# A change to a kernel

A Trainium2 kernel in raw Bass for eight cores. Each change is traced through the code before it is run; then its result is given, and at the end why.

## The inputs

From the reference program:

~~~python
D_MODEL = 1024
BATCH = 8
SEQ = 2048
DEPTH = 1
DEC_BATCH = 16
DEC_SEQ = 32
CHUNK = 64
D_MIX = D_MODEL
D_CONV = D_MIX // 2
CONV_WIDTH = 31
CONV_BUF = CONV_WIDTH - 1
D_HGRN = D_MIX - D_CONV
HGRN_HEADS = 4
HGRN_DK = D_HGRN // HGRN_HEADS
HGRN_DV = D_HGRN // HGRN_HEADS
D_IN = 2 * D_CONV + 4 * D_HGRN
SPLITS = (D_CONV, 2 * D_CONV, 2 * D_CONV + D_HGRN, 2 * D_CONV + 2 * D_HGRN, 2 * D_CONV + 3 * D_HGRN)
N_MEM = 256
MEM_HEADS = 4
MEM_HEAD_DIM = D_MODEL // MEM_HEADS
D_FF = 2816
EPS = 1e-6
def setup_inputs(seed: int = 0) -> dict:
    key = jax.random.key(seed)
    ks = iter(jax.random.split(key, 40))
    def nrm(shape, scale):
        return jax.random.normal(next(ks), shape, jnp.float32) * scale
    def gain(shape):
        return 1.0 + nrm(shape, 0.02)
    return {
        'x_prompt': nrm((BATCH, SEQ, D_MODEL), 1.0),
        'x_sample': nrm((DEC_BATCH, DEC_SEQ, D_MODEL), 1.0),
        'mem_prompt': nrm((BATCH, N_MEM, D_MODEL), 1.0),
        'state_conv': nrm((DEPTH, DEC_BATCH, CONV_BUF, D_CONV), 0.5),
        'state_hgrn': nrm((DEPTH, DEC_BATCH, HGRN_HEADS, HGRN_DK, HGRN_DV), 0.5),
        'cache_mem_k': nrm((DEPTH, DEC_BATCH, N_MEM, MEM_HEADS, MEM_HEAD_DIM), 1.0),
        'cache_mem_v': nrm((DEPTH, DEC_BATCH, N_MEM, MEM_HEADS, MEM_HEAD_DIM), 1.0),
        'ffn1_norm': gain((DEPTH, D_MODEL)),
        'ffn1_w_gate': nrm((DEPTH, D_MODEL, D_FF), D_MODEL ** -0.5),
        'ffn1_w_up': nrm((DEPTH, D_MODEL, D_FF), D_MODEL ** -0.5),
        'ffn1_w_down': nrm((DEPTH, D_FF, D_MODEL), D_FF ** -0.5),
        'mix_norm': gain((DEPTH, D_MODEL)),
        'w_in': nrm((DEPTH, D_MODEL, D_IN), D_MODEL ** -0.5),
        'conv_dw': nrm((DEPTH, CONV_WIDTH, D_CONV), CONV_WIDTH ** -0.5),
        'conv_dw_b': nrm((DEPTH, D_CONV), 0.02),
        'conv_ln_g': gain((DEPTH, D_CONV)),
        'conv_ln_b': nrm((DEPTH, D_CONV), 0.02),
        'hgrn_lb': nrm((DEPTH + 1, D_HGRN), 0.1),
        'hgrn_norm': gain((DEPTH, HGRN_HEADS, HGRN_DV)),
        'w_out': nrm((DEPTH, D_MIX, D_MODEL), D_MIX ** -0.5),
        'mem_norm': gain((DEPTH, D_MODEL)),
        'mem_wk': nrm((DEPTH, D_MODEL, D_MODEL), D_MODEL ** -0.5),
        'mem_wv': nrm((DEPTH, D_MODEL, D_MODEL), D_MODEL ** -0.5),
        'xattn_norm': gain((DEPTH, D_MODEL)),
        'xattn_wq': nrm((DEPTH, D_MODEL, D_MODEL), D_MODEL ** -0.5),
        'xattn_wo': nrm((DEPTH, D_MODEL, D_MODEL), D_MODEL ** -0.5),
        'ffn2_norm': gain((DEPTH, D_MODEL)),
        'ffn2_w_gate': nrm((DEPTH, D_MODEL, D_FF), D_MODEL ** -0.5),
        'ffn2_w_up': nrm((DEPTH, D_MODEL, D_FF), D_MODEL ** -0.5),
        'ffn2_w_down': nrm((DEPTH, D_FF, D_MODEL), D_FF ** -0.5),
        'final_norm': gain((D_MODEL,)),
    }
~~~

## The kernel

This version passes the check below. Parts that the changes do not touch are left out, as marked.

~~~python
import numpy as np
from contextlib import ExitStack
import concourse.bass as bass
import concourse.mybir as mybir
from concourse.bass_utils import run_bass_kernel_spmd
F32 = mybir.dt.float32
BF16 = mybir.dt.bfloat16
AF = mybir.ActivationFunctionType
ALU = mybir.AluOpType
AX = mybir.AxisListType
D = 1024
KC = 8
# ... lines 13 to 31 left out
    def wait_ge(self, sem, v):
        if v > self.had.get(sem.name, 0):
            self.had[sem.name] = v
            self.e.wait_ge(sem, v)
def rows_of(t):
    return 128 if t < 16 else 64
def build_nc():
# ... lines 39 to 75 left out
    with ExitStack() as st:
# ... lines 77 to 100 left out
        gn = sb("gn", [128, 4], F32)
        egl = [sb(f"egl{i}", [128, 4, 8], F32) for i in range(2)]
        def at(off, name, shape, dt):
            with ExitStack() as ph:
                if off:
                    ph.enter_context(nc.sbuf_tensor("fill_" + name, [128, off // 2], BF16))
                return ph.enter_context(nc.sbuf_tensor("sb_" + name, list(shape), dt))
        XN0 = [0, 8192, 16384, 24576, 30720]
        W0G, W0U, W0D = 33792, 41984, 50176
        W1G, W1U, W1D = 58368, 66560, 74752
        SGO, HTO, TO = 82944, 87040, 95232
        TL = 130048
        def ffn_place(tag, xn, wg, wu, wd, sgo, hto):
            return ([at(xn[b], f"xnT{b}_{tag}", [128, KC, FB[b][1]], BF16) for b in range(5)],
                    [at(wg[s], f"wg{s}_{tag}", [128, KC, 512], BF16) for s in range(2)],
                    [at(wu[s], f"wu{s}_{tag}", [128, KC, 512], BF16) for s in range(2)],
                    [at(wd[s], f"wd{s}_{tag}", [128, 4, D], BF16) for s in range(2)],
                    [at(sgo + 2048 * i, f"sg{i}_{tag}", [128, 512], F32) for i in range(2)],
                    [at(hto + 4096 * i, f"hT{i}_{tag}", [128, 4, 512], BF16) for i in range(2)])
        ffn_mem = [ffn_place("f1", XN0, (W0G, W1G), (W0U, W1U), (W0D, W1D), SGO, HTO),
                   ffn_place("f2", [8192, 0, 16384, 24576, 30720], (33792, 107520), (41984, 115712), (82944, 66560), 95232, 99328)]
        yb = [at(50176 + 4096 * i, f"yb{i}", [128, D], F32) for i in range(4)]
        memt = at(TO, "memt", [128, 2, D], F32)
        kvo = [at(TO + 2048 * i, f"kvo{i}", [128, 512], F32) for i in range(2)]
        ktst = at(TO + 4096, "ktst", [128, KC, NMEM], BF16)
        mnT = at(TO + 8192, "mnT", [128, KC, NMEM], BF16)
        wkv = at(TO + 12288, "wkv", [128, KC, D], BF16)
        kb = at(TO + 28672, "kb", [128, 2, D], BF16)
# ... lines 129 to 135 stand in the diff
        clb = at(TL + 1344, "clb", [128, 4], F32)
        winc = [at(W0G, "wincv", [128, KC, 512], BF16), at(W0U, "wincg", [128, KC, 512], BF16)]
        xgC = [at(8192 * i, f"xgC{i}", [128, KC, 512], BF16) for i in range(2)]
        xgS = at(94208, "xgS", [128, KC, 64], BF16)
        ymc = at(16384, "ymc", [128, 4, T], BF16)
        acc = at(W0D, "acc", [128, 4, 512], F32)
        ubuf = [at(58368 + 4352 * i, f"ubuf{i}", [128, 16, 136], BF16) for i in range(2)]
        ustg0 = at(67072, "ustg", [128, 4, 4, 128], BF16)
        ustg = [ustg0] + [xres[:, t, :].bitcast(BF16).rearrange("p (c f n) -> p c f n", c=4, f=4) for t in (7, 11)]
        USTG = [0, 1, 0, 2]
        yh = at(71168, "yh", [128, 4, 512], BF16)
        tnc = [at(75264 + 2048 * i, f"tnc{i}", [128, 512], F32) for i in range(2)]
        cbB = at(79360, "cbB", [128, 512], F32)
        ubufS = at(81408, "ubufS", [128, 16, 32], BF16)
        ustgS = at(82944, "ustgS", [128, 4, 4, 16, 2], BF16)
        uext = at(83968, "uext", [128, 4, 30], F32)
        uextS = at(84448, "uextS", [128, 4, 2, 30], F32)
        hist = [at(85408 + 2048 * i, f"hist{i}", [32, 512], F32) for i in range(2)]
        cvo = at(89504, "cvo", [30, 512], F32)
        win = [xres[:, 2 * i:2 * i + 2, :].rearrange("p a b -> p (a b)").bitcast(BF16).rearrange("p (k f) -> p k f", k=KC)
               for i in (0, 1, 2, 3)]
        wout = xres[:, 8:12, :].rearrange("p a b -> p (a b)").bitcast(BF16).rearrange("p (c f) -> p c f", c=KC)
        qk0 = xres[:, 12:14, :].rearrange("p a b -> p (a b)").bitcast(BF16)
        qd = [qk0[:, 0:2048].rearrange("p (h n) -> p h n", h=4), at(50176, "qd1", [128, 4, 512], BF16)]
        kd = [qk0[:, 2048:4096].rearrange("p (h n) -> p h n", h=4), at(54272, "kd1", [128, 4, 512], BF16)]
        xr = [xres[:, 14 + i, :] for i in range(3)]
        xgH = [at(8192 * i, f"xgH{i}", [128, KC, 512], BF16) for i in range(2)]
        fgt = [at(33792 + 2048 * i, f"fgt{i}", [128, 512], F32) for i in range(2)]
# ... lines 164 to 183 left out
        tri64 = at(TL, "tri64", [128, 128], F32)
        tri32 = at(TL + 512, "tri32", [64, 64], F32)
# ... lines 186 to 196 left out
        mx = at(TL + 1024, "mx", [128, 8], F32)
        nmx = at(TL + 1056, "nmx", [128, 8], F32)
        rsum = at(TL + 1088, "rsum", [128, 8], F32)
        rrec = at(TL + 1120, "rrec", [128, 8], F32)
# ... lines 201 to 228 left out
        s_cvu = sem("s_cvu"); s_acc = sem("s_acc"); s_bs = sem("s_bs"); s_bg = sem("s_bg"); s_lr = sem("s_lr")
# ... lines 230 to 442 left out
        def pool(e):
# ... lines 444 to 508 left out
                if i == 0:
                    ffn_group(0, v1, 5)
            win_v = w_in.rearrange("(k p) f -> p k f", p=128)
            w.wait_ge(s_pu, U[25])
            e.dma_start(out=winc[0][:], in_=win_v[:, :, 0:512]).then_inc(l_winc, 16)
            e.dma_start(out=winc[1][:], in_=win_v[:, :, 512:1024]).then_inc(l_winc, 16)
            rstds(NBMIX, 0, 8)
            w.wait_ge(s_pd, XA)
            for i in range(2):
                e.memset(hist[i][:], 0.0).then_inc(s_hz, 1)
            e.memset(ubuf[0][:, :, 0:8], 0.0).then_inc(s_halo, 1)
            def win_load(part, b):
                e.dma_start(out=win[part], in_=win_v[:, :, 1024 + part * 512:1536 + part * 512]).then_inc(l_win[part], 16)
            def ln_root(b, rows):
                w.wait_ge(s_bg, 4 * b + 4)
                e.tensor_scalar(out=lrs[0:rows, :], in0=bag[0:rows, :, 1], scalar1=EPS, scalar2=None, op0=ALU.add).then_inc(s_lr, 1)
                w.wait_ge(s_lr, 2 * b + 1)
                e.tensor_tensor(out=lrs[0:rows, :], in0=lrs[0:rows, :], in1=mhalf[0:rows, :], op=ALU.pow).then_inc(s_lr, 1)
            def halo(b):
                w.wait_ge(l_ub[(b - 1) % 2], 256 * ((b - 1) // 2 + 1))
                if b >= 2:
                    w.wait_ge(s_cvu, 4 * (b - 1))
                e.tensor_copy(out=ubuf[b % 2][:, :, 0:8], in_=ubuf[(b - 1) % 2][:, :, 128:136]).then_inc(s_halo, 1)
            w.wait_ge(t_x1[0], 16)
            win_load(0, 0)
            win_load(1, 0)
            rstds(NBMIX, 8, 12)
            halo(1)
            w.wait_ge(t_x1[1], 16)
# ... lines 538 to 552 stand in the diff
                if h >= 2:
                    w.wait_ge(l_ub[1], 512)
                e.tensor_scalar(out=wout[:, 4 + h, :], in0=xr[h % 3], scalar1=gn[:, h:h + 1], scalar2=None, op0=ALU.mult).then_inc(s_wog, 1)
            fold(0)
            fold(1)
            def egl_copy(i):
                b, h = i // 4, i % 4
                w.wait_ge(s_eg, i + 1)
                if b >= 2:
                    w.wait_ge(s_S, 8 * (b - 1))
                if i < 16:
                    e.tensor_copy(out=egl[b % 2][:, h, :],
                                  in_=eg[:, :].rearrange("p (c j) -> p c j", j=64)[:, :, 63]).then_inc(s_egl, 1)
                else:
                    e.tensor_copy(out=egl[0][:, :, 0:2],
                                  in_=eg[:, 0:256].rearrange("p (h c j) -> p h c j", h=4, j=32)[:, :, :, 31]).then_inc(s_egl, 1)
            def o_root(t):
                rows = rows_of(t)
                w.wait_ge(s_osq, t + 1)
                e.tensor_scalar(out=rso[t % 2][0:rows, :], in0=osum[t % 2][0:rows, :], scalar1=EPS, scalar2=None, op0=ALU.add).then_inc(s_rso, 1)
                w.wait_ge(s_rso, 2 * t + 1)
                e.tensor_tensor(out=rso[t % 2][0:rows, :], in0=rso[t % 2][0:rows, :], in1=mhalf[0:rows, :], op=ALU.pow).then_inc(s_rso, 1)
# ... lines 575 to 584 stand in the diff
            w.wait_ge(s_yT, 17)
            w.wait_ge(s_acc, 20)
            w.wait_ge(s_cue, 8)
            e.memset(Sst[:], 0.0).then_inc(s_hz, 1)
            e.memset(Sb[0][:], 0.0).then_inc(s_hz, 1)
            for u in range(-3, 17):
                if u >= 0:
                    o_root(u)
                if u + 5 <= 16:
                    egl_copy(u + 5)
                if u in (12, 13):
                    rstds(NBATT, 2 * (u - 12), 2 * (u - 12) + 2)
                if u == 16:
                    rstds(NBATT, 4, 8)
            w.wait_ge(s_yy, 17)
            w.wait_ge(s_o, 17)
            for i in range(2):
                e.dma_start(out=Vt[1 + i][:], in_=cv_in[i].rearrange("(t p) d -> p t d", p=128)).then_inc(l_cvs, 16)
            v2 = ffn_views(w2g, w2u, w2d)
            rstds(NBATT, 8, 17)
            w.wait_ge(s_grp, made("aq", 31))
            ffn_first(1, v2, 0)
            ffn_first(1, v2, 1)
            w.wait_ge(t_S, 48)
            w.wait_ge(s_ares, 2)
            ffn_first(1, v2, 2)
            rstds(NBF2, 0, 4)
            w.wait_ge(s_ares, 34)
            ffn_group(1, v2, 1)
            rstds(NBF2, 4, NT)
            for gi in range(2, 6):
                ffn_group(1, v2, gi)
            rstds(NBFIN, 0, NT)
        def pe(e):
            w = Waits(e)
            def norm_T(n, rows=128):
                w.wait_ge(s_idb, 1)
                w.wait_ge(s_xn, n + 1)
# ... lines 623 to 757 left out
            def y_T(b, cc):
                w.wait_ge(s_yh, 4 * b + 4)
                w.wait_ge(s_ymc, 4 * b + cc)
                w.wait_ge(s_hc, 2)
                for p in range(4):
                    mm = e.matmul(B7[:, :].rearrange("q (n f) -> q f n", f=4)[:, p, :], lhsT=yh[:, p, cc * 128:(cc + 1) * 128], rhs=idb[:],
                                  start=True, stop=True)
                mm.then_inc(s_yT, 1)
# ... lines 766 to 800 left out
            def conv_unit(b, j):
                k = 4 * b + j
                bank = (B5, B6)[k % 2]
                w.wait_ge(s_xa, XA)
                if k >= 2:
                    w.wait_ge(s_acc, k - 1)
                w.wait_ge(s_toep, 16)
                if b < 4:
                    w.wait_ge(l_ub[b % 2], 256 * (b // 2 + 1))
                    w.wait_ge(s_halo, b + 1)
                else:
                    w.wait_ge(l_ubS, 256)
                rows = 128 if b < 4 else 16
                for q in range(4):
                    cb = 4 * j + q
                    for s in (1, 2, 3, 4, 5, 6, 7, 8, 0):
                        lhs = ubuf[b % 2][:, cb, s:s + 128] if b < 4 else ubufS[:, cb, 2 * s:2 * s + 16]
                        if s > 0:
                            mm = e.matmul(bank[0:rows, q * 128:(q + 1) * 128], lhsT=lhs,
                                          rhs=toep[:, cb, 4 * s - 2:4 * s + 2, :].rearrange("p a b -> p (a b)"),
                                          start=(s == 1), stop=False)
                        else:
                            mm = e.matmul(bank[0:rows, q * 128:q * 128 + 64], lhsT=lhs,
                                          rhs=toep[:, cb, 0:2, :].rearrange("p a b -> p (a b)"), start=False, stop=True)
                mm.then_inc(s_cvu, 1)
            def conv_out(k):
                w.wait_ge(s_tn, 20)
                w.wait_ge(s_cvo, k)
                w.wait_ge(s_cue, 4 if k == 0 else 8)
                w.wait_ge(l_idf, 16)
                for cc in range(4):
                    src = uext[:, cc, :] if k == 0 else uextS[:, cc, k - 1, :]
                    mm = e.transpose(out=B4[0:30, cc * 128:(cc + 1) * 128], in_=src, identity=idf[:])
                mm.then_inc(s_cop, 1)
            def conv():
                for b in range(3):
                    pairs(b, range(4))
                    if b >= 2:
                        y_T(b - 2, 0)
                    if b >= 1:
                        for j in range(4):
                            conv_unit(b - 1, j)
                            if b >= 2 and j < 3:
                                y_T(b - 2, j + 1)
# ... lines 845 to 876 left out
            def h_tokens(kind, part, t):
                b = t // 4
                rows = rows_of(t)
                bank = group_bank(kind, t)
                w.wait_ge(l_win[part], 16)
                if b < 4:
                    w.wait_ge(l_xg[b % 2], 16 * (b // 2 + 1))
                for k in range(KC):
                    lhs = xgH[b % 2][:, k, (t % 4) * 128:(t % 4) * 128 + 128] if b < 4 else xgS[:, k, :]
                    mm = e.matmul(bank[0:rows, :], lhsT=lhs, rhs=win[part][:, k, :], start=(k == 0), stop=(k == KC - 1))
                mm.then_inc(s_grp, 1)
            def h_head(kind, part, i):
                b, h = i // 4, i % 4
                bank = group_bank(kind, i)
                w.wait_ge(l_win[part], 16)
                if b < 4:
                    w.wait_ge(l_xg[b % 2], 16 * (b // 2 + 1))
                    for k in range(KC):
                        mm = e.matmul(bank[:, :], lhsT=win[part][:, k, h * 128:(h + 1) * 128], rhs=xgH[b % 2][:, k, :],
                                      start=(k == 0), stop=(k == KC - 1))
                else:
                    w.wait_ge(s_xTc, NBMIX + NT)
                    for hh in range(4):
                        for k in range(KC):
                            mm = e.matmul(bank[:, hh * 64:(hh + 1) * 64], lhsT=win[part][:, k, hh * 128:(hh + 1) * 128],
                                          rhs=xgS[:, k, :], start=(k == 0), stop=(k == KC - 1))
                mm.then_inc(s_grp, 1)
# ... lines 904 to 911 left out
            def h_scores(t):
                b, lo, rows = t // 4, (t % 4) * 128, rows_of(t)
                w.wait_ge(s_qd, heads_done(b))
                w.wait_ge(s_acc, 20)
# ... lines 916 to 983 left out
            def h_slot(u):
                t = u + 1
                i = u + 7
                tile = 0 <= t <= 16
                aq = list(AQS.get(u, ()))
                if tile:
                    k_T(t)
                    h_scores(t)
                if 0 <= u + 3 <= 16:
                    h_tokens("v", 2, u + 3)
                if tile and aq:
                    attn_q(0, aq.pop(0))
                if tile:
                    h_state(t, 0)
                if 0 <= u + 3 <= 16:
                    h_tokens("g", 3, u + 3)
                if tile and aq:
                    attn_q(0, aq.pop(0))
                if tile:
                    h_state(t, 1)
                if u >= 0:
                    h_yT(u, 36 if u <= 12 else 38 if u == 13 else 40)
                if i <= 16:
                    h_head("q", 0, i)
                    h_head("f", 1, i)
                for c in aq:
                    attn_q(0, c)
                if tile:
                    h_o(t)
                if u == 16:
                    w.wait_ge(s_hTc, 17)
                    norm_T(NBATT + 4)
                if u >= 0:
                    h_out(u, 0)
                    if u in (12, 13):
                        norm_T(NBATT + 2 * (u - 12))
                    if u == 16:
                        norm_T(NBATT + 5)
                    h_out(u, 1)
                    if u in (12, 13):
                        norm_T(NBATT + 2 * (u - 12) + 1)
# ... lines 1025 to 1103 left out
                    if 0 <= a <= 16:
                        w.wait_ge(s_PTc, a + 1)
                    norm_T(nn[0], 64 if nn[0] == NBATT + 16 else 128)
                if a >= 1 and len(qq) == 0:
                    attn_o(a - 1, 1)
                if 0 <= a <= 16:
                    p_v(a)
                if a >= 1 and len(qq) > 0:
                    attn_o(a - 1, 1)
                if len(nn) > 1:
                    norm_T(nn[1])
            norms_before = {}
            total = 42
            for a in range(-1, 18):
                norms_before[a] = total
                total += len(ANORM.get(a, [])) + (1 if 11 <= a <= 14 else 0)
            ffn(0)
            conv()
            pairs(3, range(4))
            y_T(1, 0)
            pairs(4, (0, 1))
            conv_unit(2, 0)
            y_T(1, 1)
            pairs(4, (2, 3))
            y_T(1, 2)
            h_slot(-7)
            y_T(1, 3)
            conv_unit(2, 1)
            conv_unit(2, 2)
# ... lines 1133 to 1155 stand in the diff
            for a in range(-1, 18):
                a_slot(a)
            w.wait_ge(s_ares, 34)
            w.wait_ge(s_ex, 68)
            w.wait_ge(s_oT, 34)
            ffn(1)
        def act(e):
            w = Waits(e)
            def square(n, t):
                rows = rows_of(t)
                w.wait_ge(s_sq, n)
                e.activation(out=sqj[0:rows, :], in_=xres[0:rows, t, :], func=AF.Square, scale=1.0 / 32.0,
                             accum_out=ss[0:rows, t:t + 1]).then_inc(s_sq, 1)
            def norm_copy(n, dst, rows=128):
                w.wait_ge(s_xT, n + 1)
                e.copy(out=dst, in_=BF[:, 0:1024].rearrange("p (k t) -> p k t", k=KC)[:, :, 0:rows]).then_inc(s_xTc, 1)
            def xT_slice(xnT, t):
                b = [b for b in range(5) if t in FT[b]][0]
                lo = (t - FT[b][0]) * 128
                return xnT[b][:, :, lo:lo + rows_of(t)]
            def kv_evict(s):
                w.wait_ge(s_kvd, s + 1)
                if s < 8:
                    mt, dh = (s % 4) // 2, s % 2
                    w.wait_ge(t_kvo[s % 2], 16 * (s // 2))
                    if s == 4:
                        w.wait_ge(t_kv, 16)
                    e.copy(out=kvo[s % 2][:], in_=B0[:, :])
# ... lines 1184 to 1271 left out
            def ymc_out(b, cc):
                w.wait_ge(s_yT, 4 * b + cc + 1)
                w.wait_ge(l_sm, 64)
                e.activation(out=ymc[:, cc, 512 * b:512 * b + 512], in_=B7[:, :], func=AF.Silu,
                             bias=clb[:, cc:cc + 1], scale=clg[:, cc:cc + 1]).then_inc(s_ymc, 1)
# ... lines 1277 to 1281 left out
            def conv_slot(b):
# ... lines 1283 to 1295 left out
                if b == 2:
                    for cc in range(4):
                        ymc_out(0, cc)
            def cvo_copy(k):
                w.wait_ge(s_cop, k + 1)
                w.wait_ge(t_cvo, 16 * k)
                w.wait_ge(s_hp, 1)
                e.activation(out=cvo[:], in_=B4[0:30, :], func=AF.Copy, scale=0.5).then_inc(s_cvo, 1)
# ... lines 1304 to 1309 left out
            def h_slot(u):
# ... lines 1311 to 1318 left out
                    e.copy(out=kdT[t % 2][0:rows, :], in_=B4b[0:rows, 0:512]).then_inc(s_kTc, 1)
                if 0 <= i6 <= 16:
                    n = head_cols(i6)
                    w.wait_ge(s_f, i6 + 1)
                    w.wait_ge(s_kd, i6 - 1)
                    e.activation(out=gc[i6 % 2][:, 0:n], in_=fgt[i6 % 2][:, 0:n], func=AF.Ln).then_inc(s_lf, 1)
                if 0 <= i5 <= 16:
                    n = head_cols(i5)
                    w.wait_ge(s_gc, i5 + 1)
                    w.wait_ge(s_egl, i5)
                    w.wait_ge(s_qd, i5)
                    e.activation(out=eg[:, 0:n], in_=gc[i5 % 2][:, 0:n], func=AF.Exp).then_inc(s_eg, 1)
                    w.wait_ge(s_eg, i5 + 1)
                    e.activation(out=gc[i5 % 2][:, 0:n], in_=gc[i5 % 2][:, 0:n], func=AF.Exp, scale=-1.0).then_inc(s_egn, 1)
                if aq and t <= 16:
                    q_copy(0, aq.pop(0))
                if 0 <= u + 3 <= 16:
                    v, rows = u + 3, rows_of(u + 3)
                    vb = GBANK[GPOS[("v", v)] % 3]
                    w.wait_ge(s_grp, made("v", v))
                    if v >= 4:
                        w.wait_ge(s_o, v - 3)
                        w.wait_ge(s_P, 2 * (v - 3))
                    e.copy(out=vtm[v % 4][0:rows, :], in_=vb[0:rows, :]).then_inc(s_vc, 1)
                if 9 <= u and t <= 15:
                    state_copy(t, 0)
                if 0 <= u + 3 <= 16:
                    gbk = GBANK[GPOS[("g", v)] % 3]
                    w.wait_ge(s_grp, made("g", v))
# ... lines 1348 to 1353 stand in the diff
                    state_copy(t, 0)
                if 0 <= i7 <= 16:
                    n = head_cols(i7)
                    qb = GBANK[GPOS[("q", i7)] % 3]
                    w.wait_ge(s_grp, made("q", i7))
                    w.wait_ge(s_qd, i7 - 1)
                    e.activation(out=qs[i7 % 2][:, 0:n], in_=qb[:, 0:n], func=AF.Silu).then_inc(s_qs, 1)
                if 0 <= t <= 15:
                    state_copy(t, 1)
                if 0 <= i7 <= 16:
                    fb = GBANK[GPOS[("f", i7)] % 3]
                    w.wait_ge(s_grp, made("f", i7))
                    w.wait_ge(s_kd, i7 - 1)
                    e.activation(out=fgt[i7 % 2][:, 0:n], in_=fb[:, 0:n], func=AF.Tanh, scale=0.5).then_inc(s_tf, 1)
                for c in aq:
                    q_copy(0, c)
                if 0 <= t <= 16:
                    rows = rows_of(t)
                    w.wait_ge(s_o, t + 1)
                    if t >= 2:
                        w.wait_ge(s_yy, t - 1)
                    for h in range(4):
                        a = e.activation(out=ojk[0:rows, h * 128:(h + 1) * 128], in_=B7[0:rows, h * 128:(h + 1) * 128], func=AF.Square,
                                         scale=float(128 ** -0.5), accum_out=osum[t % 2][0:rows, h:h + 1])
                    a.then_inc(s_osq, 1)
                if u == 11:
                    w.wait_ge(l_x2[0], 16)
                    for x in (0, 1):
                        square(NBATT + x, x)
# ... lines 1383 to 1442 left out
                    q_copy(*qc)
                if len(nn) > 0:
                    attn_copy(nn[0])
                if 11 <= a <= 14:
                    norm_copy(NBF2 + a - 11, ffn_mem[1][0][0][:, :, (a - 11) * 128:(a - 10) * 128])
                if len(nn) > 1:
                    attn_copy(nn[1])
                for t in ANORM.get(a + 1, []):
                    if a + 1 >= 0:
                        w.wait_ge(l_x2[t // 4 if t < 14 else 3], 16)
                        w.wait_ge(s_res, 34)
                        square(NBATT + t, t)
                if 10 <= a <= 13:
                    w.wait_ge(s_ares, 2 * (a - 10) + 2)
                    square(NBF2 + a - 10, a - 10)
            ffn(0)
            for b in range(4):
                conv_slot(b)
            w.wait_ge(s_lb, 1)
            e.activation(out=th[:], in_=lbd[:], func=AF.Tanh, scale=0.5).then_inc(s_lb, 1)
            ymc_out(1, 0)
            tanh_gate(4, 0)
            tanh_gate(4, 1)
            ymc_out(1, 1)
            tanh_gate(4, 2)
            tanh_gate(4, 3)
            ymc_out(1, 2)
            h_slot(-7)
# ... lines 1471 to 1488 stand in the diff
            for a in range(-1, 18):
                a_slot(a)
            ffn(1)
        def dve(e):
            w = Waits(e)
            def norm_scale(n, t, gains):
                rows = rows_of(t)
                w.wait_ge(s_rs, n + 1)
                w.wait_ge(l_gb, 16 * gains)
                w.wait_ge(s_xT, n - 1)
                e.scalar_tensor_tensor(out=xnb[n % 2][0:rows, :], in0=xres[0:rows, t, :], scalar=rstd[0:rows, t:t + 1], in1=gb[0:rows, :],
                                       op0=ALU.mult, op1=ALU.mult).then_inc(s_xn, 1)
            def toep_build(cb):
                w.wait_ge(l_wl, 32)
                w.wait_ge(s_kvd, 8)
                if not 6 <= cb <= 12:
                    w.wait_ge(s_kvd, 14)
                    w.wait_ge(t_kv, 64)
                    w.wait_ge(t_kvo[0], 64)
                    w.wait_ge(t_kvo[1], 64)
                e.tensor_tensor(out=toep[:, cb, :, :], in0=wl[:, cb, :].unsqueeze(2).to_broadcast([128, 34, 32]),
                                in1=sel[:, :].unsqueeze(1).to_broadcast([128, 34, 32]), op=ALU.mult).then_inc(s_toep, 1)
            def ffn(p):
                xnT, wgs, wus, wds, sg, hT = ffn_mem[p]
                nb = (NBF1, NBF2)[p]
                gains = (1, 5)[p]
                def scale(t):
                    if p == 0:
# ... lines 1517 to 1599 left out
                    if b == 2:
                        w.wait_ge(l_ub[0], 256)
                    if b == 3:
                        w.wait_ge(t_x1[2], 16)
                        w.wait_ge(s_xn, NBMIX + 12)
                    if b == 3:
                        e.scalar_tensor_tensor(out=uext[:, cc, :], in0=tn[:, 482:512], scalar=1.0, in1=bank[:, 482:512],
                                               op0=ALU.add, op1=ALU.mult).then_inc(s_cue, 1)
                    e.scalar_tensor_tensor(out=ustg[USTG[b]][:, cc, :, :],
                                           in0=tn[:, :].rearrange("p (n f) -> p f n", f=4), scalar=1.0,
                                           in1=bank[:, :].rearrange("p (n f) -> p f n", f=4), op0=ALU.add, op1=ALU.mult).then_inc(s_cu, 1)
                else:
                    e.scalar_tensor_tensor(out=uextS[:, cc, :, :], in0=tn[:, 0:64].rearrange("p (s j) -> p s j", s=2)[:, :, 2:32], scalar=1.0,
                                           in1=bank[:, 0:64].rearrange("p (s j) -> p s j", s=2)[:, :, 2:32],
                                           op0=ALU.add, op1=ALU.mult).then_inc(s_cue, 1)
                    for s in range(2):
                        a = e.scalar_tensor_tensor(out=ustgS[:, cc, :, 8:16, s].rearrange("p f n -> p n f"),
                                                   in0=tn[:, s * 32:(s + 1) * 32].rearrange("p (n f) -> p n f", f=4), scalar=1.0,
                                                   in1=bank[:, s * 32:(s + 1) * 32].rearrange("p (n f) -> p n f", f=4),
                                                   op0=ALU.add, op1=ALU.mult)
                    a.then_inc(s_cu, 1)
            def conv_evict(b, j):
                k = 4 * b + j
                rows = 128 if b < 4 else 16
                bank = (B5, B6)[k % 2]
                w.wait_ge(l_ch, 48)
                w.wait_ge(s_cvu, k + 1)
                w.wait_ge(s_yh, 4 * b)
                e.tensor_tensor(out=acc[0:rows, :, j * 128:(j + 1) * 128].rearrange("p f (q c) -> p q f c", q=4),
# ... lines 1629 to 1644 stand in the diff
                w.wait_ge(s_bg, 4 * b + 4)
                w.wait_ge(s_yT, 4 * b)
                for p in range(4):
                    e.tensor_scalar(out=yh[0:rows, p, :], in0=acc[0:rows, p, :], scalar1=bag[0:rows, p, 0:1], scalar2=lrs[0:rows, p:p + 1],
                                    op0=ALU.subtract, op1=ALU.mult).then_inc(s_yh, 1)
            def conv_slot(b):
                if b == 0:
                    mix_scale(4)
                if b >= 2:
                    ln_stats(b - 2)
                glu(b, 0)
                mix_scale(4 * b + 5)
                if b >= 2:
                    ln_scale(b - 2)
                glu(b, 1)
                mix_scale(4 * b + 6)
                glu(b, 2)
                mix_scale(4 * b + 7)
                glu(b, 3)
                mix_scale(4 * b + 8)
                if 1 <= b < 3:
                    for j in range(4):
                        conv_evict(b - 1, j)
            def hist_in():
                w.wait_ge(s_hp, 1)
                for i in range(2):
                    e.tensor_scalar(out=ustgS[:, :, :, 0:8, i],
                                    in0=B7[:, i * 128:(i + 1) * 128].rearrange("p (c m f) -> p c f m", c=4, f=4),
                                    scalar1=2.0, scalar2=None, op0=ALU.mult).then_inc(s_hc, 1)
# ... lines 1674 to 1754 left out
                    return x[:, h, :] if b < 4 else x[:, :, 0:64]
                def cols(x):
                    return x[:, :] if b < 4 else x[:, 0:256].rearrange("p (h n) -> p h n", h=4)
                w.wait_ge(s_qs, i + 1)
                w.wait_ge(s_eg, i + 1)
                if b >= 2:
                    w.wait_ge(s_o, 4 * (b - 1))
                    w.wait_ge(s_AT, 4 * (b - 1))
                e.tensor_tensor(out=heads(qd[b % 2]), in0=cols(qs[i % 2]), in1=cols(eg), op=ALU.mult).then_inc(s_qd, 1)
                w.wait_ge(s_egn, i + 1)
                w.wait_ge(s_f, i + 1)
                if b >= 2:
                    w.wait_ge(s_kT, 4 * (b - 1))
                e.scalar_tensor_tensor(out=heads(kd[b % 2]), in0=cols(fgt[i % 2]), scalar=1.0, in1=cols(gc[i % 2]),
                                       op0=ALU.subtract, op1=ALU.mult).then_inc(s_kd, 1)
            def h_slot(u):
                t = u + 1
                if u >= 1:
                    h_res(u - 1, 0)
                if 0 <= t <= 16:
                    h_mask(t)
                if u >= 0:
                    h_y(u)
                if u >= 1:
                    h_res(u - 1, 1)
                if 0 <= t <= 16:
                    h_state(t, 0)
                if 0 <= u + 5 <= 16:
# ... lines 1783 to 1788 stand in the diff
                    h_state(t, 1)
                if 0 <= u + 7 <= 16:
                    h_f(u + 7)
                if u in (12, 13):
                    attn_scale(2 * (u - 12))
                    attn_scale(2 * (u - 12) + 1)
                if u == 16:
                    attn_scale(4)
                    attn_scale(5)
            def attn_scale(t):
                w.wait_ge(l_x2[t // 4 if t < 14 else 3], 16)
                if t >= 14:
                    w.wait_ge(s_res, 34)
                norm_scale(NBATT + t, t, 4)
            def maxima(a):
                rows = rows_of(a)
                m0 = 4 * (a % 2)
                if a >= 2:
                    w.wait_ge(s_nmx, a - 1)
                    w.wait_ge(s_ex, 4 * (a - 1))
                for hb in range(2):
                    w.wait_ge(s_sc, 2 * a + hb + 1)
                    e.tensor_reduce(out=mx[0:rows, m0 + 2 * hb:m0 + 2 * hb + 2],
                                    in_=(B4, B5)[hb][0:rows, :].rearrange("p (a b) -> p a b", a=2),
                                    axis=AX.X, op=ALU.max).then_inc(s_mx, 1)
                w.wait_ge(s_mx, 2 * a + 2)
                e.tensor_scalar(out=nmx[0:rows, m0:m0 + 4], in0=mx[0:rows, m0:m0 + 4], scalar1=-1.0 / 16.0, scalar2=None,
                                op0=ALU.mult).then_inc(s_nmx, 1)
# ... lines 1817 to 1852 left out
                    norm_scale(NBF2 + a - 11, a - 11, 5)
                if a >= 1:
                    attn_res(a - 1, 0)
                if a + 1 <= 16:
                    normalize(a + 1)
                if len(nn) > 1:
                    attn_scale(nn[1])
                if 0 <= a <= 16:
                    o_copy(a, 0)
                    o_copy(a, 1)
            w.wait_ge(l_idf, 16)
            e.tensor_copy(out=idb[:], in_=idf[:]).then_inc(s_idb, 1)
            ffn(0)
            conv_slot(0)
            hist_in()
            lower_bound()
            conv_slot(1)
            for b in (2, 3):
                conv_slot(b)
            f_consts()
            glu(4, 0)
            glu(4, 1)
            conv_evict(2, 0)
            glu(4, 2)
            glu(4, 3)
            h_slot(-7)
            conv_evict(2, 1)
            conv_evict(2, 2)
            h_slot(-6)
# ... lines 1882 to 1898 stand in the diff
                a_slot(a)
            attn_res(16, 1)
            ffn(1)
        with nc.Block() as block:
            block.tensor(pe)
            block.scalar(act)
            block.vector(dve)
            block.gpsimd(pool)
            block.sync(sp)
    return nc
def _consts():
    ident = np.eye(128, dtype=np.float32)
    s = np.arange(128)[:, None]
    t = np.arange(128)[None, :]
    tri64 = ((s // 64 == t // 64) & (s <= t)).astype(np.float32)
    s2 = np.arange(64)[:, None]
    t2 = np.arange(64)[None, :]
    tri32 = ((s2 // 32 == t2 // 32) & (s2 <= t2)).astype(np.float32)
    rst64 = np.ones((128, 512), np.float32)
    rst64[:, ::64] = 0.0
    rst32 = np.ones((128, 64), np.float32)
    rst32[:, ::32] = 0.0
    sel = np.zeros((128, 32), np.float32)
    sel[np.arange(128), np.arange(128) % 32] = 0.5
    return dict(ident=ident, tri64=-tri64, tri32=-tri32, rst64=rst64, rst32=rst32, sel=sel)
def _fm4(v):
    return np.ascontiguousarray(np.asarray(v, np.float32).reshape(4, 128).T)
def _taps(cw):
    cw = np.asarray(cw, np.float32)
# ... lines 1928 to 1980 left out
~~~

## The check

Each version is built for the chip and then run in the instruction-level simulator with its race detector on. The run must end, and the outputs must be finite and agree with the reference within bounds. A version can fail by a data race, a semaphore race, a deadlock, NaN or inf, wrong values, a read of memory that it has not written, or a refusal by the build. The simulator fills memory that was never written with NaN and refuses most reads of bytes that still belong to an earlier tile.

## Change 1, to the kernel above

~~~diff
--- before.py
+++ after.py
@@ -129,7 +129,7 @@
         toep = at(TO, "toep", [128, 16, 34, 32], BF16)
         wl = at(TL, "wl", [128, 16, 34], BF16)
         sel = at(TL + 1088, "sel", [128, 32], BF16)
-        bst = at(TL + 1152, "bst", [128, 4, 6], F32)
+        bst = at(92160, "bst", [128, 4, 4, 6], F32)
         bag = at(TL + 1248, "bag", [128, 4, 2], F32)
         lrs = at(TL + 1280, "lrs", [128, 4], F32)
         clg = at(TL + 1312, "clg", [128, 4], F32)
@@ -538,15 +538,15 @@
             w.wait_ge(s_xn, NBMIX + 8)
             win_load(2, 1)
             rstds(NBMIX, 12, 16)
+            ln_root(0, 128)
             halo(2)
             win_load(3, 1)
-            ln_root(0, 128)
             w.wait_ge(t_x1[2], 16)
             w.wait_ge(s_xn, NBMIX + 12)
             e.dma_start(out=wout[:, 0:4, :], in_=w_out[0:512, :].rearrange("(c p) d -> p c d", p=128)).then_inc(l_wout, 16)
             rstds(NBMIX, 16, 17)
+            ln_root(1, 128)
             halo(3)
-            ln_root(1, 128)
             w.wait_ge(l_sm, 64)
             def fold(h):
                 w.wait_ge(l_wog[h % 3], 16 * (h // 3 + 1))
@@ -575,10 +575,10 @@
             fold(2)
             ln_root(2, 128)
             egl_copy(0)
+            egl_copy(1)
             ln_root(3, 128)
+            ln_root(4, 16)
             fold(3)
-            egl_copy(1)
-            ln_root(4, 16)
             w.wait_ge(s_cvu, 20)
             e.dma_start(out=wq[:], in_=wq_d.rearrange("(k p) f -> p k f", p=128)).then_inc(l_wq, 16)
             e.dma_start(out=wo[:], in_=wo_d.rearrange("(k p) f -> p k f", p=128)).then_inc(l_wo, 16)
@@ -1133,23 +1133,34 @@
             h_slot(-6)
             conv_unit(2, 3)
             h_slot(-5)
-            for j in range(4):
-                conv_unit(3, j)
-                y_T(2, j)
+            conv_unit(3, 0)
+            conv_unit(3, 1)
             h_slot(-4)
+            y_T(2, 0)
+            conv_unit(3, 2)
+            y_T(2, 1)
+            conv_unit(3, 3)
+            y_T(2, 2)
+            h_tokens("v", 2, 0)
+            h_tokens("g", 3, 0)
+            y_T(2, 3)
+            h_head("q", 0, 4)
+            h_head("f", 1, 4)
             conv_unit(4, 0)
+            conv_unit(4, 1)
             y_T(3, 0)
-            conv_unit(4, 1)
+            conv_unit(4, 2)
             y_T(3, 1)
-            conv_unit(4, 2)
+            conv_unit(4, 3)
+            y_T(3, 2)
             conv_out(0)
-            y_T(3, 2)
-            conv_unit(4, 3)
+            h_tokens("v", 2, 1)
+            h_tokens("g", 3, 1)
             y_T(3, 3)
-            h_slot(-3)
+            conv_out(1)
+            h_head("q", 0, 5)
+            h_head("f", 1, 5)
             y_T_sample()
-            conv_out(1)
-            h_slot(-2)
             conv_out(2)
             for u in range(-1, 17):
                 h_slot(u)
@@ -1348,6 +1359,11 @@
                     if v >= 4:
                         w.wait_ge(s_yy, v - 3)
                     e.activation(out=sgh[v % 4][0:rows, :], in_=gbk[0:rows, :], func=AF.Silu).then_inc(s_gt, 1)
+                if u == -3:
+                    ymc_out(2, 3)
+                if u == -2:
+                    ymc_out(3, 3)
+                    cvo_copy(1)
                 if aq and t <= 16:
                     q_copy(0, aq.pop(0))
                 if 0 <= t <= 15 and u < 9:
@@ -1471,18 +1487,17 @@
             ymc_out(1, 3)
             h_slot(-6)
             h_slot(-5)
-            for cc in range(4):
-                ymc_out(2, cc)
             h_slot(-4)
+            ymc_out(2, 0)
+            ymc_out(2, 1)
+            ymc_out(2, 2)
+            h_slot(-3)
             ymc_out(3, 0)
             ymc_out(3, 1)
+            ymc_out(3, 2)
             cvo_copy(0)
-            ymc_out(3, 2)
-            ymc_out(3, 3)
-            h_slot(-3)
+            h_slot(-2)
             ymc_sample()
-            cvo_copy(1)
-            h_slot(-2)
             cvo_copy(2)
             for u in range(-1, 17):
                 h_slot(u)
@@ -1629,16 +1644,21 @@
                                 in0=bank[0:rows, :].rearrange("p (q f c) -> p q f c", q=4, f=4),
                                 in1=cbB[0:rows, j * 128:(j + 1) * 128].rearrange("p (q c) -> p q c", q=4).unsqueeze(2).to_broadcast([rows, 4, 4, 32]),
                                 op=ALU.add).then_inc(s_acc, 1)
+                if j > 0:
+                    ln_part(b, j - 1)
+            def ln_part(b, j):
+                rows = 128 if b < 4 else 16
+                w.wait_ge(s_acc, 4 * b + j + 1)
+                w.wait_ge(s_bg, 4 * b)
+                for p in range(4):
+                    e.bn_stats(out=bst[0:rows, p, j, :], in_=acc[0:rows, p, j * 128:(j + 1) * 128]).then_inc(s_bs, 1)
             def ln_stats(b):
                 rows = 128 if b < 4 else 16
-                w.wait_ge(s_acc, 4 * b + 4)
-                w.wait_ge(s_bg, 4 * b)
-                for p in range(4):
-                    e.bn_stats(out=bst[0:rows, p, :], in_=acc[0:rows, p, :]).then_inc(s_bs, 1)
-                w.wait_ge(s_bs, 4 * b + 4)
+                ln_part(b, 3)
+                w.wait_ge(s_bs, 16 * b + 16)
                 w.wait_ge(s_yh, 4 * b)
                 for p in range(4):
-                    e.bn_aggr(out=bag[0:rows, p, :], in_=bst[0:rows, p, :]).then_inc(s_bg, 1)
+                    e.bn_aggr(out=bag[0:rows, p, :], in_=bst[0:rows, p, :, :].rearrange("t a b -> t (a b)")).then_inc(s_bg, 1)
             def ln_scale(b):
                 rows = 128 if b < 4 else 16
                 w.wait_ge(s_lr, 2 * b + 2)
@@ -1783,6 +1803,8 @@
                     h_qkd(u + 5)
                 if 0 <= u + 6 <= 16:
                     h_scan(u + 6)
+                if u in (-5, -3, -2):
+                    ln_scale({-5: 2, -3: 3, -2: 4}[u])
                 if u >= 0:
                     h_yTc(u)
                 if 0 <= t <= 16:
@@ -1882,17 +1904,16 @@
             conv_evict(2, 3)
             ln_stats(2)
             h_slot(-5)
-            ln_scale(2)
-            for j in range(4):
-                conv_evict(3, j)
+            conv_evict(3, 0)
+            conv_evict(3, 1)
+            h_slot(-4)
+            conv_evict(3, 2)
+            conv_evict(3, 3)
             ln_stats(3)
-            h_slot(-4)
-            ln_scale(3)
+            h_slot(-3)
             for j in range(4):
                 conv_evict(4, j)
             ln_stats(4)
-            h_slot(-3)
-            ln_scale(4)
             for u in range(-2, 17):
                 h_slot(u)
             for a in range(-1, 18):
~~~

### Trace

1. The diff, hunk by hunk.
 - `bst` moves from `TL + 1152` to 92160 and becomes [128, 4, 4, 6] F32, 384 bytes.
 - Pool: `ln_root(0)` moves ahead of `halo(2)`, and `ln_root(1)` ahead of `halo(3)` (s_lr, s_halo, `lrs`).
 - Pool: `egl_copy(1)` moves ahead of `ln_root(3)`, and `ln_root(4)` ahead of `fold(3)` (s_egl, s_lr, s_wog).
 - PE: `h_slot(-3)` and `h_slot(-2)` are spelled out and interleaved with conv_unit, y_T and conv_out (B4 to B7, s_cvu, s_yT, s_cop, s_grp).
 - ACT: `ymc_out(2, 3)`, `ymc_out(3, 3)` and `cvo_copy(1)` go inside h_slot, and the rest is reordered (s_ymc, s_cvo).
 - DVE: bn_stats is split per j in `ln_part`; s_bs now reaches 16 per block, and bn_aggr takes 24 values.
 - DVE: `ln_scale(2)`, `(3)` and `(4)` go inside h_slot at u = -5, -3 and -2, after `h_scan`.
 - DVE: conv_evict and ln_stats are redistributed around the slots.

2. `bst` placement. The new range is 92160 to 92544. `cvo` ends at 89504 + 2048 = 91552, and `xgS` starts at 94208, so the printed conv buffers leave it free. FFN 1's `hT1` covers 91136 to 95232, but the first conv_evict follows s_cvu, and conv_unit waits `s_xa, XA`. Lines 164 to 183 hold further buffers that are not printed, so an overlap there cannot be decided.

3. Split statistics. Is the s_bs count right? For b = 0, `conv_evict(0, 1..3)` calls parts 0, 1 and 2, and `ln_stats(0)` calls part 3. That is 4 × 4 = 16 increments, matching the wait for `16 * b + 16`. For b = 4 the total is 80, also matching. Part j reads `acc[.., j * 128:(j + 1) * 128]` after `s_acc >= 4 * b + j + 1`, exactly the columns conv_evict j wrote. Overwriting `bst` waits `s_bg >= 4 * b`, so the previous bn_aggr has finished. Each partition row of 24 values is contiguous, four groups of 6 over equal counts of 128. The wait and the shape agree.

4. `acc` reuse. conv_evict(3, 0) waits `s_yh >= 12`, supplied by `ln_scale(2)` in the earlier DVE slot -5. conv_evict(4, 0) waits `s_yh >= 16`, supplied by `ln_scale(3)` in slot -3, which is issued before it. Neither of these waits blocks the queue on its own later work.

5. Early Pool moves. Does `ln_root(0)` ahead of `halo(2)` close a cycle? It waits `s_bg >= 4`, from `ln_stats(0)` at the head of DVE conv_slot(2). That needs conv_unit(0, *), whose halo requirement is `s_halo >= 1`, met by the memset. For `ln_root(1)`, s_bg 8 needs conv_unit(1, *), which wants `s_halo >= 2`, from the earlier `halo(1)`. `halo(2)` and `halo(3)` serve only later units. No cycle.

6. PE expansion. Slot u = -3 has t = -2, so no tile work; it issues v 0, g 0, q 4 and f 4. Slot -2 issues v 1, g 1, q 5 and f 5. The unrolled lines carry these same calls in the same order within each slot, so the order of the groups is unchanged.

7. Slots -5 and -4 across engines. DVE slot -5 runs h_qkd(0), needing `s_eg >= 1`. ACT makes that in slot -5 with `w.wait_ge(s_egl, i5)` at 0. Then `ln_scale(2)` needs s_lr 6 from `ln_root(2)`, which Pool issues before `egl_copy(0)`. In slot -4, ACT's eg for i5 = 1 needs `s_egl >= 1`, from `egl_copy(0)`. Both proceed.

8. Slot -3. h_qkd(2) needs `s_eg >= 3`, and ACT's i5 = 2 waits `s_egl >= 2`. `egl_copy(1)` waits only `s_eg >= 2` and now precedes `ln_root(3)`, so it supplies this. Then `ln_scale(3)` needs s_lr 8, from `ln_root(3)` on `s_bg >= 16`, from `ln_stats(3)` issued before the slot. This slot closes.

9. Slot -2: does the same ordering hold for `ln_scale(4)`? In DVE's h_slot(-2) the order is `h_qkd(u + 5)` = h_qkd(3), then h_scan(4), then `ln_scale(4)`. h_qkd(3) waits `w.wait_ge(s_eg, i + 1)`, that is 4. ACT makes the fourth s_eg increment in its slot -2, i5 = 3, behind `w.wait_ge(s_egl, i5)`, that is 3. The third s_egl increment is `egl_copy(2)`.

10. Where Pool issues `egl_copy(2)`. Only `egl_copy(0)` and `egl_copy(1)` stand before the loop. The loop `for u in range(-3, 17)` issues `egl_copy(u + 5)`, so u = -3 gives index 2. Ahead of that loop stand `w.wait_ge(s_yT, 17)`, `w.wait_ge(s_acc, 20)` and `w.wait_ge(s_cue, 8)`. Pool therefore needs s_yT at 17 before it can bring s_egl to 3.

11. Who brings s_yT to 17. `y_T(b, cc)` runs for b = 0 to 3 and cc = 0 to 3, one increment each: 16. The seventeenth belongs to `y_T_sample()`, whose body is not printed. Its operand is the sample block's normalized `yh`, which `ln_scale(4)` alone writes, on the s_yh increments after 16. Could the sample transpose go without it? That would read `yh` before its values exist, and the base passed with `ln_scale(4)` ahead of h_slot(-2), so a wait on s_yh above 16 is what a correct body must contain.

12. The ring. DVE h_qkd(3) waits s_eg 4; ACT waits s_egl 3; Pool waits s_yT 17 before `egl_copy(2)`; PE `y_T_sample` waits the s_yh increments of `ln_scale(4)`; and `ln_scale(4)` stands behind h_qkd(3) on DVE's own queue. The Trainium skill says VectorE and ScalarE queues are strict FIFO, so `ln_scale(4)` cannot pass. In the base, DVE issued `ln_scale(4)` between h_slot(-3) and h_slot(-2), when only `s_egl >= 2` was needed, so the ring was open.

13. Can the `had` cache drop a wait? It skips only values already waited for. ACT had waited s_egl up to 2, so 3 is emitted. DVE had waited s_eg up to 3, so 4 is emitted. Every link stands on every schedule.

14. Remaining ACT moves. `ymc_out(3, 3)` and `cvo_copy(1)` come after eg in slot -2, so they sit behind the same blocked wait. `cvo_copy(1)` also holds back conv_out(2), whose `s_cvo, k` wait is 2. This does not loosen the ring.

15. Weighing. The statistics, buffer reuse and early Pool order hold in the printed lines. The unprinted overlap of `bst` is only possible, while the four-engine ring around slot -2 does not depend on timing. The forecast is that the run stops with DVE, ACT, Pool and PE waiting on each other; the one unprinted link is the s_yh wait in `y_T_sample`.

Verdict before the run: it deadlocks (chance of passing: 4 in 100).

### Result

The version deadlocked.

~~~text
DeadlockException: Deadlock detected!
simulate(): machine quiescent with 5 timeline(s) still parked — deadlock:
  Core 0: PE waits for ACT, ACT waits for PL, PL waits for PE.
  Core 0: PE is stuck at I-4972 (EventSemaphore, just before kernel.py:895): s_vc (Sem212) is 1 and must be >= 2. ACT I-11788 (TensorCopy, kernel.py:1353) would add 1, but comes 5 instructions after I-11783, where ACT is stuck; 15 more instructions would add to it.
  Core 0: ACT is stuck at I-11783 (EventSemaphore, just before kernel.py:1341): s_egl (Sem221) is 2 and must be >= 3. PL I-16662 (TensorCopy, kernel.py:564) would add 1, but comes 6 instructions after I-16656, where PL is stuck; 14 more instructions would add to it.
  Core 0: PL is stuck at I-16656 (EventSemaphore, just before kernel.py:588): s_yT (Sem203) is 16 and must be >= 17. PE I-4998 (Matmult, kernel.py:771) would add 1, but comes 26 instructions after I-4972, where PE is stuck.
  Core 0: SP is stuck at I-17202 (EventSemaphore, just before kernel.py:389): s_cvo (Sem206) is 1 and must be >= 2. ACT I-11795 (Activation, kernel.py:1314) would add 1, but comes 12 instructions after I-11783, where ACT is stuck; 1 more instruction would add to it.
  Core 0: DVE is stuck at I-14377 (EventSemaphore, just before kernel.py:1783): s_eg (Sem219) is 3 and must be >= 4. ACT I-11784 (Activation, kernel.py:1341) would add 1, but comes 1 instruction after I-11783, where ACT is stuck; 13 more instructions would add to it.
~~~

## Why change 1 failed

Another version passed the same check. Against the failing version:

~~~diff
--- before.py
+++ after.py
@@ -577,7 +577,9 @@
             egl_copy(0)
             egl_copy(1)
             ln_root(3, 128)
+            egl_copy(2)
             ln_root(4, 16)
+            egl_copy(3)
             fold(3)
             w.wait_ge(s_cvu, 20)
             e.dma_start(out=wq[:], in_=wq_d.rearrange("(k p) f -> p k f", p=128)).then_inc(l_wq, 16)
@@ -587,7 +589,7 @@
             w.wait_ge(s_cue, 8)
             e.memset(Sst[:], 0.0).then_inc(s_hz, 1)
             e.memset(Sb[0][:], 0.0).then_inc(s_hz, 1)
-            for u in range(-3, 17):
+            for u in range(-1, 17):
                 if u >= 0:
                     o_root(u)
                 if u + 5 <= 16:
~~~

The message's ring is PE, ACT, Pool. PE stops wanting `s_vc` at 2. Likely this is `h_head("f", 1, 5)`: with three rotating group banks, f 5 comes three groups after v 1, and so reuses its bank. The v 1 copy is in ACT's slot -2, behind `w.wait_ge(s_egl, i5)` at 3. The third increment is `egl_copy(2)`, the first trip of `for u in range(-3, 17)`, which Pool reaches only past `w.wait_ge(s_yT, 17)`. The seventeenth increment is `y_T_sample()`, which the change put behind f 5; PE's I-4998 comes 26 instructions after the stuck I-4972.

In the earlier passing kernel `y_T_sample()` stood before `h_slot(-2)` on PE, and `ln_scale(4)` and `ymc_out(3, 3)` stood before it on DVE and ACT, so Pool's wait could be met without slot -2. DVE, at `s_eg` 4, and SP, at `s_cvo` 2, are parked behind ACT, outside the ring.

The repair issues `egl_copy(2)` before that Pool wait, which cuts the ring. `egl_copy(3)` moves too, and the loop starting at -1 (index 4) avoids issuing the two twice. This cures the order. The rule is the code's: an engine cannot run an instruction behind its own unmet wait. A chip would hang as well, since the waits are real; the skill page on hangs lists unsatisfiable semaphore waits as a cause.

The trace in hindsight. The forecast was right, but the ring was partly wrong. Steps 9 to 11 decided it: ACT's `s_egl` 3 behind `egl_copy(2)`, behind `s_yT` 17.

Step 12, "PE `y_T_sample` waits the s_yh increments": PE never got there; it stopped on `s_vc`, 1 of 2. Step 15, "DVE, ACT, Pool and PE waiting on each other": the reported ring has three engines, without DVE, and PE's link in it is the wait on `s_vc`, not the s_yh wait that the step names.

Step 6 compared the groups only, and missed that `y_T_sample()` now follows v 1, g 1, q 5 and f 5. Step 11's `s_yh` wait rests on a left-out body and no run shows it. Step 2's overlap doubt is settled for the simulator by the passing version, which keeps `bst`.

To carry over. When calls are moved across unrolled pipeline slots on several engines, list for each wait which engine's later call supplies it, and check that calls moved behind a bank-reusing group do not feed the eviction that group waits for.
